# A change to a kernel

A Trainium2 kernel in raw Bass. Each change is traced through the code before it is run; then its result is given, and at the end why.

## The inputs

From the reference program:

~~~python
D_MODEL = 1024
BATCH = 1
SEQ = 512
DEPTH = 1
DEC_BATCH = 8
DEC_SEQ = 16
PAST_LEN = 128
CHUNK = 64
Q_BLOCK = 128
N_MIXERS = 2
SB_HEADS = 16
SB_HEAD_DIM = D_MODEL // SB_HEADS
RW_HEAD_DIM = 64
RW_HEADS = D_MODEL // RW_HEAD_DIM
DECAY_LORA = 64
AAA_LORA = 64
GATE_LORA = 160
N_EXPERTS = 16
N_GROUPS = 4
EXPERTS_PER_GROUP = N_EXPERTS // N_GROUPS
TOP_K = 2
D_EXPERT = 512
NORM_EPS = 1e-6
LNX_EPS = 64e-5
kernel_name = 'hybrid_stickbreak_rwkv7_grouped_moe_stream_step'
_drawn_inputs = setup_inputs
def setup_inputs(seed: int = 0) -> dict:
    key = jax.random.key(seed)
    ks = iter(jax.random.split(key, 48))
    f32 = jnp.float32
    nrm = lambda shape, scale: jax.random.normal(next(ks), shape, f32) * scale
    D = D_MODEL
    return {
        'x_prompt': nrm((BATCH, SEQ, D), 1.0),
        'x_sample': nrm((DEC_BATCH, DEC_SEQ, D), 1.0),
        'cache_sb_k': nrm((DEC_BATCH, PAST_LEN, SB_HEADS, SB_HEAD_DIM), 1.0),
        'cache_sb_v': nrm((DEC_BATCH, PAST_LEN, SB_HEADS, SB_HEAD_DIM), 1.0),
        'state_rw_wkv': nrm((DEC_BATCH, RW_HEADS, RW_HEAD_DIM, RW_HEAD_DIM), 0.5),
        'state_rw_shift': nrm((DEC_BATCH, 1, D), 1.0),
        'c_prompt': nrm((BATCH, D), 1.0),
        'c_sample': nrm((DEC_BATCH, D), 1.0),
        'ada_w': nrm((DEPTH, D, 6 * D), 0.5 * D ** -0.5),
        'ada_b': nrm((DEPTH, 6 * D), 0.02),
        'norm_mix_g': 1.0 + nrm((DEPTH, D), 0.02),
        'norm_ffn_g': 1.0 + nrm((DEPTH, D), 0.02),
        'final_norm_g': 1.0 + nrm((D,), 0.02),
        'sb_w_qkv': nrm((D, 3 * D), D ** -0.5),
        'sb_w_o': nrm((D, D), D ** -0.5),
        'rw_mu': jax.random.uniform(next(ks), (6, D), f32, 0.0, 1.0),
        'rw_w_r': nrm((D, D), D ** -0.5),
        'rw_w_k': nrm((D, D), D ** -0.5),
        'rw_w_v': nrm((D, D), D ** -0.5),
        'rw_w0': jax.random.uniform(next(ks), (D,), f32, -5.0, 0.0),
        'rw_w1': nrm((D, DECAY_LORA), D ** -0.5),
        'rw_w2': nrm((DECAY_LORA, D), 0.5 * DECAY_LORA ** -0.5),
        'rw_a0': nrm((D,), 0.3),
        'rw_a1': nrm((D, AAA_LORA), D ** -0.5),
        'rw_a2': nrm((AAA_LORA, D), 0.5 * AAA_LORA ** -0.5),
        'rw_g1': nrm((D, GATE_LORA), D ** -0.5),
        'rw_g2': nrm((GATE_LORA, D), GATE_LORA ** -0.5),
        'rw_k_k': 0.85 + nrm((D,), 0.02),
        'rw_k_a': 1.0 + nrm((D,), 0.02),
        'rw_r_k': nrm((RW_HEADS, RW_HEAD_DIM), 0.1),
        'rw_lnx_g': 1.0 + nrm((D,), 0.02),
        'rw_lnx_b': nrm((D,), 0.02),
        'rw_w_o': nrm((D, D), D ** -0.5),
        'router_w': nrm((D, N_EXPERTS), D ** -0.5),
        'router_bias': nrm((N_EXPERTS,), 0.01),
        'exp_w_gate': nrm((DEPTH, N_EXPERTS, D, D_EXPERT), D ** -0.5),
        'exp_w_up': nrm((DEPTH, N_EXPERTS, D, D_EXPERT), D ** -0.5),
        'exp_w_down': nrm((DEPTH, N_EXPERTS, D_EXPERT, D), D_EXPERT ** -0.5),
    }
def setup_inputs(seed=0):
    import zlib
    import numpy as np
    out = dict(_drawn_inputs(seed))
    spreads = {}
    factors = {'norm_mix_g': 3.01, 'final_norm_g': 2.883}
    for name, (base, spread) in spreads.items():
        noise = np.random.default_rng([zlib.crc32(name.encode()), seed]).standard_normal(out[name].shape)
        drawn = base * np.exp(spread * noise) if base else spread * noise
        out[name] = __import__('jax').numpy.asarray(drawn.astype(out[name].dtype))
    for name, factor in factors.items():
        out[name] = (out[name] * factor).astype(out[name].dtype)
    return out
~~~

## The kernel

This version passes the check below. Parts that the changes do not touch are left out, as marked.

~~~python
from contextlib import ExitStack
import concourse.bass as bass
from concourse import mybir
F32 = mybir.dt.float32
I32 = mybir.dt.int32
BF16 = mybir.dt.bfloat16
F32R = mybir.dt.float32r
ALU = mybir.AluOpType
ACT = mybir.ActivationFunctionType
AX_X = mybir.AxisListType.X
P = 128
D = 1024
KD = D // P
SEQ = 512
NS = 8
SS = 16
# ... lines 17 to 20 left out
NTP = SEQ // P
# ... lines 22 to 24 left out
NPAIR = H // 2
CW = 32
NG4 = P // CW
ADW = 512
# ... lines 29 to 32 left out
FE = 512
# ... lines 34 to 40 left out
def build(nc, io, ctx):
    def sb(name, shape, dt=F32, c=ctx):
        return c.enter_context(nc.sbuf_tensor(name, shape, dt))
    def next_place():
        return -(-nc.sbuf_base // 32) * 32
    def sem(name):
        return ctx.enter_context(nc.semaphore(name))
# ... lines 48 to 50 left out
    ident = sb("ident", [P, P])
# ... lines 52 to 67 left out
    mod_rows = sb("mod_rows", [P, 8, ADW], c=phase_a)
# ... lines 69 to 96 left out
    ZC = 6 * 512
    ZH = ZC // 2
    ew_at = next_place()
    ew_t = sb("ew_t", [P, ZC], c=phase_a)
    ew_a = sb("ew_a", [P, ZC], c=phase_a)
    ew_w = sb("ew_w", [P, ZC], c=phase_a)
    rows_lo = nc.alloc_sbuf_tensor_at("rows_lo", [P, 6, ADW], F32R, offset=mod_rows_at, align_bytes=32)
    rows_hi = nc.alloc_sbuf_tensor_at("rows_hi", [P, 6, ADW], F32R, offset=ew_at, align_bytes=32)
    ada_w11 = nc.alloc_sbuf_tensor_at("ada_w11", [P, KD, ADW], F32, offset=h_T_at, align_bytes=32)
    ada_w3 = nc.alloc_sbuf_tensor_at("ada_w3", [P, KD, ADW], F32, offset=ew_at + 4 * (ZC + 2 * D), align_bytes=32)
    c_rows = mod_rows[:, 6:8, :].rearrange("p a n -> p (a n)")
    c_tmp = mod_rows[:, 4:6, :].rearrange("p a n -> p (a n)")
    in_rows = v_T[0:64, 0:P]
    xs = [ew_t[:, 0:1024], ew_t[:, 1024:2048], ew_t[:, 2048:3072], ew_a[:, 0:1024], ew_a[:, 1024:2048]]
# ... lines 111 to 176 left out
    UK = KD // RING
# ... lines 178 to 211 left out
    z = ctx.enter_context(nc.psum_tensor("z", [P, ZC], F32))
    fill_ps = ctx.enter_context(nc.psum_tensor("fill_ps", [P, 2, 512], F32))
    turned_pick = z[:, 2048:2048 + NT * P]
    def zb(b, a=0, e=512):
        return z[:, 512 * b + a:512 * b + e]
    def backwards(buf, first, n):
        return bass.AP(tensor=buf, offset=first + n - 1, ap=[[ZC, P], [-1, n]])
    Q_ROWS = (896, 0, 512, 1024)
    PAST_ROWS = 256
    SEGMENTS = ((1024, 512), (512, 384), (896, P), (0, 256), (256, 256))
    K_ROWS = (0, 512, 1024, 896)
    SELF_T, PAST_T = 1280, 1408
    TURNS = tuple((K_ROWS[kb] + P * (qt - kb), Q_ROWS[qt] + P * kb) for kb in range(NTP) for qt in range(kb, NTP)) \
# ... lines 225 to 265 left out
    mod_T_mm = sem("mod_T_mm")
    ada_mm = sem("ada_mm")
    ada_kept = sem("ada_kept")
    z_ready = sem("z_ready")
    fill_ready = sem("fill_ready")
    fill_kept = sem("fill_kept")
    ada11_loaded = sem("ada11_loaded")
    hidden_set = sem("hidden_set")
    left_ready = sem("left_ready")
# ... lines 275 to 280 stand in the diff
    wT_kept = sem("wT_kept")
    o_ready = sem("o_ready")
    o_kept = sem("o_kept")
    rows_loaded = sem("rows_loaded")
    exp_loaded = [sem(f"{c}_loaded") for c in ("gate", "up", "down")]
    x_slot_loaded = sem("x_slot_loaded")
    second_loaded = sem("second_loaded")
    last_down_loaded = sem("last_down_loaded")
    y_slot_stored = sem("y_slot_stored")
# ... lines 290 to 297 left out
    rows_hi_ready = sem("rows_hi_ready")
    rows_lo_ready = sem("rows_lo_ready")
# ... lines 300 to 356 left out
    def phase_b_sync(sp):
        sp.wait_ge(ada_kept, 4 + NPAIR)
        sp.dma_start(mod_rows[BIAS_ROW:BIAS_ROW + 1, :, :].rearrange("p a n -> p (a n)"),
# ... lines 360 to 396 left out
        first = next_of(0)
        sp.wait_ge(lo_ready, RING)
        fetch_over(0, 0, *first)
        sp.wait_ge(lo_ready, 2 * RING)
        fetch_over(1, 0, *first)
# ... lines 402 to 411 left out
        before = next_of(m, -1)
# ... lines 413 to 428 left out
        for i, t in enumerate(TILES):
            sp.wait_ge(y_ready, i + 1)
            dst = yp_v[:, t, :] if t < NTP else ys_v
            sp.dma_start(dst, early_y[:, t, :]).then_inc(y_stored, 16)
        sp.wait_ge(y_stored, 16 * NT)
    def load_expert(sp, i, e, b, cond):
        more = {} if cond is None else {"cond": cond}
        dst = exp_w[:, bass.ds(b, 1), i * 4096:(i + 1) * 4096].rearrange("p b (k f) -> p b k f", f=(FE, FE, D)[i])
        src = io[("exp_w_gate", "exp_w_up", "exp_w_down")[i]][0].rearrange("e (p k) f -> p e k f", p=P)
        sp.dma_start(dst, src[:, bass.ds(e, 1)], **more).then_inc(exp_loaded[i], 16)
    def load_down(sp, e, cond, ks, done):
        dst = exp_w[:, bass.ds(e % 2, 1), 8192 + ks[0] * D:8192 + ks[0] * D + len(ks) * D].rearrange("p b (k f) -> p b k f", f=D)
        src = io["exp_w_down"][0].rearrange("e (p k) f -> p e k f", p=P)
        sp.dma_start(dst, src[:, bass.ds(e, 1), ks[0]:ks[0] + len(ks)], cond=cond).then_inc(done, 16)
# ... lines 443 to 446 left out
    def hi_unit(act, b, u):
        act.activation(w_hi[:, u % RING, :].unsqueeze(1), raw_unit(b, u), ACT.Copy).then_inc(hi_ready, 1)
    def lo_unit(dve, b, u):
        dve.tensor_tensor(w_lo[:, u % RING, :].unsqueeze(1), raw_unit(b, u), w_hi[:, u % RING, :].bitcast(F32).unsqueeze(1),
                          ALU.subtract).then_inc(lo_ready, 1)
# ... lines 452 to 455 left out
    def phase_b_pool(pool):
# ... lines 457 to 490 left out
        for i, first in enumerate((-2.0 * P, -1.0 * P, -2.0 * P - 1.0)):
# ... lines 492 to 509 left out
        for t in range(NT):
            pool.tensor_scalar(last_pick[:, t, :], lane_f[:, :], last_at[:, t:t + 1], last_gate[:, t:t + 1],
                               ALU.is_equal, ALU.mult).then_inc(pick_ready, 1)
# ... lines 513 to 534 left out
    def rms(act, src, dst, done, count):
        act.activation(sq_tmp[:, :], src, ACT.Square, accum_out=dst).then_inc(sq_ready, 1)
        act.wait_ge(sq_ready, count)
        act.activation(dst, dst, ACT.Sqrt, scale=1.0 / D, bias=eps1[:, 0:1]).then_inc(done, 1)
    def phase_b_act(act):
        act.wait_ge(wo_loaded[1], 16)
        for r, dst in ((1, gate1), (3, shift2)):
            act.wait_ge(rows_mm, r + 1)
            act.activation(dst[:, 1, :], pair_ps(r), ACT.Copy).then_inc(rows_kept_act, 1)
        for k in range(NPAIR):
# ... lines 545 to 548 left out
            act.activation(wo_hi[:, k, :], w_o[:, k, D // 2:D], ACT.Copy).then_inc(wo_hi_ready, 1)
        last = NT - 1
# ... lines 551 to 553 left out
        def keep_h2T(u):
            act.wait_ge(h2T_mm, u + 1)
            act.activation(h_T[:, :, u * P:(u + 1) * P], turned_h2(u).rearrange("p (k c) -> p k c", c=P),
                           ACT.Copy).then_inc(h2T_kept, 1)
        def keep_logits(u):
# ... lines 559 to 561 left out
            act.activation(logits_T[:, :], fill_ps[:, 1, 0:P], ACT.Copy).then_inc(route_kept, 1)
        act.wait_ge(proj_added, NT)
        act.activation(sq_tmp[:, 0:D // 2], x_tok[:, last, 0:D // 2], ACT.Square,
                       accum_out=std2[:, last:NT]).then_inc(sq_ready, 1)
# ... lines 566 to 577 left out
        act.activation(sq_tmp[:, D // 2:D], x_tok[:, last, D // 2:D], ACT.Square,
                       accum_out=std2[:, last:NT]).then_inc(sq_ready, 1)
        act.wait_ge(sq_ready, 2 * NT + 1)
        act.activation(std2[:, last:NT], std2[:, last:NT], ACT.Sqrt, scale=1.0 / D, bias=rstd[:, last:NT]).then_inc(std2_ready, 1)
# ... lines 582 to 584 left out
        for i in range(2):
# ... lines 586 to 588 left out
            act.activation(h_T[:, 4 * i:4 * i + 4, last * P:NT * P],
                           turned_h2(last)[:, 512 * i:512 * i + 512].rearrange("p (k c) -> p k c", c=P),
                           ACT.Copy).then_inc(h2T_kept, 1)
        keep_logits(last)
        act.wait_ge(logits_ready, NT)
        act.activation(s_e[:, :, :], fill_ps[:, 0, 0:NT * NE].rearrange("p (t e) -> p t e", e=NE), ACT.Exp,
                       scale=-1.0).then_inc(sig_exp, 1)
        for r in (6, 7):
            act.wait_ge(rows_mm, r + 1)
            act.activation(gate2[:, r - 6, :], pair_ps(r), ACT.Copy).then_inc(rows_kept_act, 1)
# ... lines 599 to 601 left out
        for c in range(2):
            act.wait_ge(first_mm, c + 1)
            act.activation(x_first[:, 512 * c:512 * c + 512], zb(2 + c), ACT.Copy).then_inc(first_kept, 1)
        act.wait_ge(x_slotT_mm, 1)
        act.activation(x_slotT_hi[:, :, :], z[:, 2048:3072].rearrange("p (k c) -> p k c", c=P),
                       ACT.Copy).then_inc(x_hi_ready, 1)
# ... lines 608 to 610 left out
        act.activation(zero_a[:, :], eps1[:, :], ACT.Sigmoid).then_inc(table_set, 1)
        act.wait_ge(table_set, 2)
        act.activation(zero_a[:, :], eps1[:, :], ACT.Copy).then_inc(y_slot_kept, 1)
        act.wait_ge(y_slot_kept, 1)
        def this_up(j):
# ... lines 616 to 629 left out
            act.activation(sig[:, :], zb(0), ACT.Sigmoid).then_inc(gate_sig, 1)
        def last_down(j):
# ... lines 632 to 634 left out
            act.activation(hidT_hi[:, :, :], fill_ps[:, 0, 0:KS * P].rearrange("p (k c) -> p k c", c=P),
                           ACT.Copy).then_inc(hidT_hi_ready, 1)
# ... lines 637 to 639 left out
        def next_x_hi(j):
            act.wait_ge(x_slotT_mm, j + 2)
            act.wait_ge(unit_used, units_before(j) + 2 * RING)
            act.activation(x_slotT_hi[:, :, :], z[:, 2048:3072].rearrange("p (k c) -> p k c", c=P),
                           ACT.Copy).then_inc(x_hi_ready, 1)
# ... lines 645 to 653 left out
        def keep_y(j):
            act.wait_ge(down_ready, j + 1)
            act.wait_ge(y_slot_stored, 16 * (j + 1))
            act.activation(y_slot[:, :], z[:, 1024:2048], ACT.Copy).then_inc(y_slot_kept, 1)
# ... lines 658 to 664 left out
        with act.Fori(1, m + 1) as j:
            act.wait_ge(table_set, j + 1)
            act.activation(zero_a[:, :], eps1[:, :], ACT.Sigmoid).then_inc(table_set, 1)
# ... lines 668 to 673 left out
        act.activation(zero_a[:, :], eps1[:, :], ACT.Sigmoid).then_inc(table_set, 1)
# ... lines 675 to 683 left out
        act.activation(sig[:, :], zb(0), ACT.Sigmoid).then_inc(gate_sig, 1)
        act.wait_ge(pick_turned, 1)
        act.activation(last_pick_T[:, :], turned_pick, ACT.Copy).then_inc(pick_kept, 1)
# ... lines 687 to 690 left out
        for i, c in enumerate((1, 0)):
            if i:
                act.wait_ge(last_y_kept, 1)
            act.activation(y_slot[:, 512 * c:512 * c + 512], zb(2 + c), ACT.Copy).then_inc(last_y_plain, 1)
# ... lines 695 to 697 left out
    def rest_of_wo(dve, c, k):
        cols = slice(c * D // 2, (c + 1) * D // 2)
        dve.wait_ge(wo_hi_ready, c * NPAIR + k + 1)
        dve.tensor_tensor(wo_lo[:, k, cols], w_o[:, k, cols], wo_hi[:, k, :].bitcast(F32),
                          ALU.subtract).then_inc(wo_lo_ready, 1)
    def keep_rows(dve, rs):
        for r in rs:
            kind, part = r // 2, r % 2
            dve.wait_ge(rows_mm, r + 1)
            if kind == 2:
                dve.wait_ge(rows_loaded, 48)
                dve.scalar_tensor_tensor(out=scale2[:, part, :], in0=pair_ps(r), scalar=1.0, in1=g_ffn[:, :],
                                         op0=ALU.add, op1=ALU.mult).then_inc(rows_kept, 1)
            else:
                dst = {0: gate1, 1: shift2}[kind]
                dve.tensor_copy(dst[:, part, :], pair_ps(r)).then_inc(rows_kept, 1)
    def add_projected(dve, q):
        c, t = divmod(q, NT)
        cols = slice(c * D // 2, (c + 1) * D // 2)
# ... lines 717 to 722 left out
        dve.tensor_tensor(tmp[:, cols], proj_ps(q), gate1[:, t // NTP, cols], ALU.mult).then_inc(proj_kept, 1)
        dve.wait_ge(proj_kept, q + 1)
        dve.tensor_tensor(x_tok[:, t, cols], x_tok[:, t, cols], tmp[:, cols], ALU.add).then_inc(proj_added, 1)
    def phase_b_dve(dve):
# ... lines 727 to 737 left out
        def normed(u, halves):
# ... lines 739 to 742 left out
            for cols in [slice(n * i, n * i + n) for i in range(halves)]:
                step(dve.scalar_tensor_tensor(out=h2_tok[:, u, cols], in0=x_tok[:, u, cols], scalar=rstd[:, u:u + 1],
                                              in1=scale2[:, part, cols], op0=ALU.mult, op1=ALU.mult))
                dve.tensor_tensor(h2_tok[:, u, cols], h2_tok[:, u, cols], shift2[:, part, cols], ALU.add).then_inc(h2_ready, 1)
# ... lines 747 to 830 left out
        dve.tensor_tensor(x_slotT_lo[:, :, :], z[:, 2048:3072].rearrange("p (k c) -> p k c", c=P),
                          x_slotT_hi[:, :, :].bitcast(F32), ALU.subtract).then_inc(x_slotT_kept, 1)
# ... lines 833 to 835 left out
        def gate_of(r, src):
            step(dve.tensor_tensor(r_tmp[:, :, :], src[:, :, :], row_f[:, :, r:r + 1].to_broadcast([P, NT, NE]), ALU.is_equal))
            step(dve.tensor_tensor(r_tmp[:, :, :], r_tmp[:, :, :], s_e[:, :, :], ALU.mult))
# ... lines 839 to 842 left out
        step(dve.tensor_tensor(s_e[:, :, :], s_e[:, :, :], tok1[:, :].unsqueeze(2).to_broadcast([P, NT, NE]), ALU.mult))
        gate_of(0, sel)
        def keep_slotT(j):
            rows_T = z[:, 2048:3072].rearrange("p (k c) -> p k c", c=P)
            dve.wait_ge(x_hi_ready, j + 1)
            dve.tensor_tensor(x_slotT_lo[:, :, :], rows_T, x_slotT_hi[:, :, :].bitcast(F32),
                              ALU.subtract).then_inc(x_slotT_kept, 1)
# ... lines 850 to 859 left out
        def keep_split_hidT(j):
            whole = fill_ps[:, 0, :].rearrange("p (k c) -> p k c", c=P)
            dve.wait_ge(hidT_hi_ready, j + 1)
            dve.tensor_copy(hidT[:, KS:KF, :], whole[:, KS:KF, :])
            dve.tensor_tensor(hidT_lo[:, :, :], whole[:, 0:KS, :], hidT_hi[:, :, :].bitcast(F32),
                              ALU.subtract).then_inc(hidT_kept, 1)
        def keep_hidT(j):
            dve.wait_ge(hidT_mm, j + 1)
            dve.tensor_copy(hidT[:, :, :], fill_ps[:, 0, :].rearrange("p (k c) -> p k c", c=P)).then_inc(hidT_kept, 1)
        def gate_by_sig(j):
            dve.wait_ge(gate_sig, j + 1)
            dve.tensor_tensor(sig[:, :], sig[:, :], zb(0), ALU.mult).then_inc(sig_step, 1)
        def keep_hid(j):
            dve.wait_ge(sig_step, j + 1)
            dve.wait_ge(unit_used, units_before(j) + 2 * RING)
            dve.tensor_tensor(hid[:, :], sig[:, :], zb(1), ALU.mult).then_inc(hid_ready, 1)
# ... lines 876 to 900 left out
        def gated_y(buf, t, r, done):
            dve.wait_ge((early_gathered, gathered)[r][t], 16)
            dve.scalar_tensor_tensor(out=buf[:, t, :], in0=buf[:, t, :], scalar=gates12[:, t, r:r + 1],
                                     in1=gate2[:, t // NTP, :], op0=ALU.mult, op1=ALU.mult).then_inc(done, 1)
# ... lines 905 to 913 left out
        def finish(i):
# ... lines 915 to 917 left out
            dve.scalar_tensor_tensor(out=early_y[:, t, :], in0=last_ps(i) if i else x_tok[:, t, :], scalar=rstd[:, t:t + 1],
                                     in1=g_fin, op0=ALU.mult, op1=ALU.mult).then_inc(y_ready, 1)
# ... lines 920 to 936 left out
        for c in range(2):
            if c:
                dve.wait_ge(last_y_plain, 1)
            dve.tensor_tensor(y_last[:, 512 * c:512 * c + 512], zb(2 + c), gate2[:, 0, 512 * c:512 * c + 512],
                              ALU.mult).then_inc(last_y_kept, 1)
# ... lines 942 to 947 left out
        dve.tensor_tensor(late_y[:, NT - 1, :], last_ps(0), gate2[:, 1, :], ALU.mult).then_inc(sample_step, 1)
# ... lines 949 to 962 left out
    def proj_ps(q):
        return fill_ps[:, q, :] if q < 2 else zb(q % 4)
    def project_out(pe, q, ks=range(NPAIR)):
        def acc(lhsT, rhs, start=False, stop=False):
            return pe.matmul(proj_ps(q), lhsT, rhs, start=start, stop=stop, skip_group_check=True)
        c, t = divmod(q, NT)
        if 2 <= q < 4:
            pe.wait_ge(rows_kept_act, 2)
        elif 4 <= q < 6:
            pe.wait_ge(rows_kept, 4)
        elif q >= 6:
            pe.wait_ge(proj_kept, q - 3)
        toks = slice(t * P, (t + 1) * P)
        for k in ks:
            if t == 0:
                pe.wait_ge(wo_lo_ready, c * NPAIR + k + 1)
                if c == 0:
                    pe.wait_ge(o_lo_ready, k + 1)
            acc(o_hi[:, k, toks], wo_hi[:, k, :], start=(k == 0))
            acc(o_hi[:, k, toks], wo_lo[:, k, 512 * c:512 * c + 512])
            mm = acc(o_lo[:, k, toks], wo_hi[:, k, :], stop=(k == NPAIR - 1))
            if q == NT - 1 and k < NPAIR - 1:
                mm.then_inc(wo_used, 1)
        if NPAIR - 1 in ks:
            mm.then_inc(proj_ready, 1)
    def turned_h2(u):
        return z[:, 0:1024] if u == NT - 1 else z[:, 2048:3072]
    def last_ps(i):
        if i == 2:
            return fill_ps[:, :, :].rearrange("p a n -> p (a n)")
        b = (0, 4, None, 2, 0)[i]
        return z[:, 512 * b:512 * b + 1024]
    def phase_b_pe(pe):
        def acc(out, lhsT, rhs, start=False, stop=False):
            return pe.matmul(out, lhsT, rhs, start=start, stop=stop, skip_group_check=True)
        def spread(r):
            kind, part = r // 2, r % 2
            for c in range(2):
                j, out = 2 * kind + c, pair_ps(r)[:, 512 * c:512 * c + 512]
                if kind < 3:
                    pe.wait_ge(rows_lo_ready, j + 1)
                    acc(out, sel_tok_r[:, part, :], rows_hi[:, j, :], start=True)
                    mm = acc(out, sel_tok_r[:, part, :], rows_lo[:, j, :], stop=True)
                else:
                    mm = acc(out, sel_tok_r[:, part, :].bitcast(F32), mod_rows[:, j, :], start=True, stop=True)
            mm.then_inc(rows_mm, 1)
        pe.wait_ge(ada_kept, 4 + NPAIR)
        pe.wait_ge(bias_loaded, 16)
# ... lines 1011 to 1018 stand in the diff
        spread(3)
        project_out(pe, 0, range(NPAIR - 2, NPAIR))
        project_out(pe, 1, range(NPAIR - 2, NPAIR))
        pe.wait_ge(rows_kept_act, 1)
        spread(4)
        pe.wait_ge(rows_kept, 2)
        spread(5)
        def turn_h2(u, ks=range(KD)):
# ... lines 1027 to 1033 left out
            for k in ks:
                mm = pe.transpose(turned_h2(u)[:, k * P:(k + 1) * P], h2_tok[:, u, k * P:(k + 1) * P], ident[:, :])
            mm.then_inc(h2T_mm, 1)
        def route(u):
# ... lines 1038 to 1040 left out
            for k in range(KD):
# ... lines 1042 to 1044 left out
                mm = acc(fill_ps[CW * g:CW * g + CW, 1, 0:P], router_w[:, k, :],
                         h_T[:, k, u * P:(u + 1) * P], start=(k < NG4), stop=(k >= NG4))
            mm.then_inc(route_mm, 1)
        def sum_route(u):
            pe.wait_ge(route_kept, u + 1)
            acc(fill_ps[:, 0, NE * u:NE * (u + 1)], logits_T[:, :], expert_sel[:, :],
                start=(u == 0), stop=True).then_inc(logits_ready, 1)
        for q in range(2, NT + 3):
            project_out(pe, q)
        turn_h2(0)
        project_out(pe, NT + 3)
        turn_h2(1)
        route(0)
        project_out(pe, NT + 4, range(4))
# ... lines 1059 to 1061 left out
        project_out(pe, NT + 4, range(4, NPAIR))
# ... lines 1063 to 1076 left out
        for t in range(NT + 1):
            for u in range(min(t, NT - 1) + 1):
                mm = acc(fill_ps[:, 1, NE * t:NE * (t + 1)], before_b[:, :] if u == t else ones_b[:, :],
                         chosen_b[:, u, :], start=(t == 0), stop=(u == min(t, NT - 1)))
        mm.then_inc(places_mm, 1)
        def turn_slot(src):
            for k in range(KD):
                mm = pe.transpose(z[:, 2048 + k * P:2048 + (k + 1) * P], src[:, :].rearrange("p (c k) -> p k c", k=KD)[:, k, :],
                                  ident[:, :])
            mm.then_inc(x_slotT_mm, 1)
        pe.wait_ge(rows_kept_act, 4)
        for c in range(2):
            for t in range(NT):
                pe.wait_ge(first_ready, t + 1)
                mm = acc(zb(2 + c), first_pick[:, t, :], h2_tok[:, t, 512 * c:512 * c + 512], start=(t == 0), stop=(t == NT - 1))
# ... lines 1092 to 1094 left out
        def half_in(j, i, us=range(RING)):
            for u in us:
                pe.wait_ge(lo_ready, units_before(j) + i * RING + u + 1)
                ks = range(UK * u, UK * (u + 1))
                for k in ks:
                    cols = slice((k - UK * u) * FE, (k - UK * u + 1) * FE)
                    acc(zb(i), x_slotT_hi[:, k, :], w_hi[:, u, cols], start=(k == 0))
                    acc(zb(i), x_slotT_hi[:, k, :], w_lo[:, u, cols])
                if i == 0 and u == 0:
                    pe.wait_ge(x_slotT_kept, j + 1)
                for k in ks:
                    cols = slice((k - UK * u) * FE, (k - UK * u + 1) * FE)
                    mm = acc(zb(i), x_slotT_lo[:, k, :], w_hi[:, u, cols], stop=(k == KD - 1))
                mm.then_inc(unit_used, 1)
        def turn_hid(j):
            pe.wait_ge(hid_ready, j + 2)
            for k in range(KF):
                mm = pe.transpose(fill_ps[:, 0, k * P:(k + 1) * P], hid[:, :].rearrange("p (c k) -> p k c", k=KF)[:, k, :], ident[:, :])
# ... lines 1113 to 1116 left out
        def split_out(j):
# ... lines 1118 to 1121 left out
            for k in range(KS):
                pe.wait_ge(lo_ready, units_before(j) + 2 * RING + k + 1)
                for c in range(2):
                    cols = slice(c * 512, c * 512 + 512)
                    acc(zb(2 + c), hidT_hi[:, k, :], w_hi[:, k, cols], start=(k == 0))
                    acc(zb(2 + c), hidT_hi[:, k, :], w_lo[:, k, cols])
                    mm = acc(zb(2 + c), hidT_lo[:, k, :], w_hi[:, k, cols])
                mm.then_inc(unit_used, 1)
            for k in range(KS, KF):
                for c in range(2):
                    mm = acc(zb(2 + c), hidT[:, k, :],
                             exp_w[:, bass.ds(b, 1), 8192 + k * D + c * 512:8192 + k * D + (c + 1) * 512], stop=(k == KF - 1))
            mm.then_inc(down_ready, 1)
        def out(j):
# ... lines 1136 to 1139 left out
            for c in range(2):
                for k in range(KF):
                    mm = acc(zb(2 + c), hidT[:, k, :],
# ... lines 1143 to 1162 left out
        for t in range(NT):
            pe.wait_ge(pick_ready, t + 1)
            mm = pe.transpose(turned_pick[:, t * P:(t + 1) * P], last_pick[:, t, :], ident[:, :])
# ... lines 1166 to 1176 left out
        def last_rows(i):
# ... lines 1178 to 1180 left out
            for c in (0, 1) if i else (1, 0):
                cols = slice(512 * c, 512 * c + 512)
# ... lines 1183 to 1186 left out
                mm = acc(last_ps(i)[:, cols], last_pick_T[:, t * P:(t + 1) * P], (y_last if i else y_slot)[:, cols],
                         start=True, stop=(i == 0))
            return mm
        def other_rows(i):
# ... lines 1191 to 1195 left out
            for src in (x_tok, late_y) if i < 3 else (x_tok,):
                for c in range(2):
                    cols = slice(512 * c, 512 * c + 512)
                    mm = acc(last_ps(i)[:, cols], ident[:, :], src[:, TILES[i], cols], stop=(src is not x_tok or i >= 3))
# ... lines 1200 to 1216 left out
    def _(sp):
# ... lines 1218 to 1226 left out
        def load_pair(p, first):
            if not first:
# ... lines 1229 to 1231 left out
            if not first:
# ... lines 1233 to 1243 left out
        sp.wait_ge(ada_mm, 1)
# ... lines 1245 to 1247 left out
        def serve_pair(p, more, last_loads=False):
# ... lines 1249 to 1251 left out
            if more:
                load_pair(p + 2, False)
            if last_loads:
                sp.wait_ge(fill_ready, (NPAIR - 1) * FILLS + 4)
                sp.dma_start(w_o[:, :, 0:D // 2], wo_v[:, :, 0:D // 2]).then_inc(wo_loaded[0], 16)
                sp.dma_start(ada_w11[:, :, :], ada_v[:, :, 11 * ADW:12 * ADW]).then_inc(ada11_loaded, 16)
# ... lines 1258 to 1260 left out
            if not last_loads:
                sp.wait_ge(ada_mm, p + 5)
# ... lines 1263 to 1269 left out
    def _(pool):
        pool.memset(ident[:, :], 0.0).then_inc(consts_set, 1)
# ... lines 1272 to 1279 left out
        pool.affine_select(out=ident[:, :], in_=ident[:, :], compare_op=ALU.not_equal, fill=1.0, base=0,
# ... lines 1281 to 1289 left out
            pool.affine_select(out=sel_tok[:, 1, :], in_=sel_tok[:, 1, :], compare_op=ALU.not_equal, fill=1.0,
                               base=-CW * g - 1, pattern=[[-1, NS], [0, SS]],
                               channel_multiplier=1).then_inc(consts_set, 1)
        pool.wait_ge(consts_set, 10 + 3 * NG4)
        pool.affine_select(out=sel_tok[:, :, :], in_=sel_tok[:, :, :], compare_op=ALU.not_equal, fill=1.0,
                           base=-BIAS_ROW, pattern=[[0, 2], [0, P]], channel_multiplier=1).then_inc(consts_set, 1)
        pool.affine_select(out=hidden[:, 3, :], in_=hidden[:, 3, :], compare_op=ALU.is_gt, fill=HIDDEN, base=0,
                           pattern=[[-1, P]], channel_multiplier=1).then_inc(hidden_set, 1)
        pool.wait_ge(hidden_set, 1)
# ... lines 1299 to 1306 stand in the diff
        act.wait_ge(c_loaded, 80)
        act.activation(c_tmp[0:NC, :], c_rows[0:NC, :], ACT.Sigmoid).then_inc(silu_sig, 1)
        act.wait_ge(x_loaded, 32)
        for t in range(NT):
            act.activation(x_sq, x_tok[:, t, :], ACT.Square, accum_out=rstd[:, t:t + 1]).then_inc(sq_ready, 1)
            act.wait_ge(sq_ready, t + 1)
        act.wait_ge(consts_set, 8)
        act.activation(rstd[:, :], rstd[:, :], ACT.Sqrt, scale=1.0 / D, bias=eps1[:, 0:1]).then_inc(std_ready, 1)
        for t in range(NT):
            act.wait_ge(rstd_ready, 1)
            act.activation(xs[t], x_tok[:, t, :], ACT.Copy, scale=rstd[:, t:t + 1]).then_inc(xs_ready, 1)
        def split_w(p, cs=range(3)):
            for c in cs:
                act.wait_ge(wqkv_loaded[c], 16 * (p + 1))
                act.activation(wp_hi[:, c], w_pair[:, c], ACT.Copy).then_inc(wp_hi_ready, 1)
        act.wait_ge(ada_mm, 3)
        split_w(0, [0])
        for k in range(KD):
            act.wait_ge(hT_ready, k + 1)
            act.activation(h_hi[:, k, 0:SEQ], h_T[:, k, 0:SEQ], ACT.Copy).then_inc(h_hi_ready, 1)
        split_w(0, [1, 2])
        act.wait_ge(hT_ready, KD + 2 * KD)
        act.activation(h_hi[:, :, SEQ:TOK], h_T[:, :, SEQ:TOK], ACT.Copy).then_inc(h_hi_ready, 1)
        split_w(1)
        act.preload_act_table(ACT.Sigmoid)
        def attend(p, split, last=False):
            heads = (slice(0, ZH), slice(ZH, ZC))
            def round_o(ks):
                for k in ks:
                    act.activation(o_hi[:, k, :], o_T[:, k, :], ACT.Copy).then_inc(o_hi_ready, 1)
            def round_wo(ks):
                for k in ks:
                    act.activation(wo_hi[:, k, :], w_o[:, k, 0:D // 2], ACT.Copy).then_inc(wo_hi_ready, 1)
# ... lines 1340 to 1358 stand in the diff
                round_wo((NPAIR - 2, NPAIR - 1))
                act.wait_ge(bias_loaded, 16)
                for j in range(6):
                    act.activation(rows_hi[:, j, :], mod_rows[:, j, :], ACT.Copy).then_inc(rows_hi_ready, 1)
            act.wait_ge(o_ready, p + 1)
            act.activation(o_T[:, bass.ds(p, 1), 0:SEQ], zb(0).unsqueeze(1), ACT.Copy)
            act.activation(o_T[:, bass.ds(p, 1), SEQ:TOK], zb(1, 0, P).unsqueeze(1), ACT.Copy).then_inc(o_kept, 1)
            if split:
                split_w(p + 2)
            if last:
                for k in (NPAIR - 2, NPAIR - 1):
                    act.wait_ge(o_kept, k + 2)
                    act.activation(o_hi[:, k, :], o_T[:, k, :], ACT.Copy).then_inc(o_hi_ready, 1)
# ... lines 1372 to 1374 left out
        attend(NPAIR - 1, False, last=True)
        phase_b_act(act)
    @block.vector
    def _(dve):
        dve.wait_ge(silu_sig, 1)
        dve.tensor_tensor(c_rows[0:NC, :], c_rows[0:NC, :], c_tmp[0:NC, :], ALU.mult).then_inc(silu_ready, 1)
        dve.wait_ge(setup_T, 1)
        dve.wait_ge(consts_set, 8)
        dve.tensor_copy(c_T[:, :, 0:NC], fill_ps[:, 0, 0:KD * NC].rearrange("p (k c) -> p k c", c=NC)).then_inc(setup_T_used, 1)
        dve.tensor_copy(ada_bT[:, :], fill_ps[:, 0, 128:128 + 6 * KD]).then_inc(setup_T_used, 1)
        dve.tensor_copy(norm_gT[:, :], fill_ps[:, 0, 128 + 6 * KD:128 + 8 * KD]).then_inc(setup_T_used, 1)
        dve.wait_ge(consts_set, 10)
        dve.tensor_copy(ident_b[:, :], ident[:, :]).then_inc(ident_b_ready, 1)
        dve.wait_ge(std_ready, 1)
        dve.reciprocal(rstd[:, :], rstd[:, :]).then_inc(rstd_ready, 1)
        for j in range(4):
            dve.wait_ge(ada_mm, j + 1)
            dve.tensor_copy(mod_rows[:, j, :], fill_ps[:, 1, :]).then_inc(ada_kept, 1)
        dve.wait_ge(mod_T_mm, 1)
        dve.tensor_tensor(mod_T[:, :, :], fill_ps[:, 0, 0:2 * KD * NC].rearrange("p (k c) -> p k c", c=NC),
                          ada_bT[:, 0:2 * KD].unsqueeze(2).to_broadcast([P, 2 * KD, NC]), ALU.add).then_inc(small_dve, 1)
        dve.wait_ge(small_dve, 1)
        dve.scalar_tensor_tensor(out=scale_T[:, :, :], in0=mod_T[:, KD:2 * KD, :], scalar=1.0,
                                 in1=norm_gT[:, 0:KD].unsqueeze(2).to_broadcast([P, KD, NC]),
                                 op0=ALU.add, op1=ALU.mult).then_inc(modT_ready, 1)
        dve.wait_ge(modT_ready, 1)
        def split_w(p, cs=range(3)):
            for c in cs:
                dve.wait_ge(wp_hi_ready, 3 * p + c + 1)
                dve.tensor_tensor(wp_lo[:, c], w_pair[:, c], wp_hi[:, c].bitcast(F32), ALU.subtract).then_inc(wp_lo_ready, 1)
        for k in range(KD + 1):
            if k < KD:
                dve.wait_ge(xsT_ready, k + 1)
                dve.tensor_scalar(h_T[:, k, 0:SEQ], zb(k % 6), scale_T[:, k, 0:1], mod_T[:, k, 0:1],
                                  ALU.mult, ALU.add).then_inc(hT_ready, 1)
            if k == 1:
                split_w(0, [0])
            if k >= 1:
                dve.wait_ge(h_hi_ready, k)
                dve.tensor_tensor(h_lo[:, k - 1, 0:SEQ], h_T[:, k - 1, 0:SEQ], h_hi[:, k - 1, 0:SEQ].bitcast(F32),
                                  ALU.subtract).then_inc(h_lo_ready, 1)
        split_w(0, [1, 2])
        def keep(p, f):
            dve.wait_ge(fill_ready, p * FILLS + fill_place(f) + 1)
            src = zb(4) if f == 8 else fill_ps[:, f % 2, :]
            blocks = src.rearrange("p (s k) -> p s k", k=P)
            if f == 0:
                ins = dve.tensor_scalar(q_T[:, 0:SEQ], src, SCALE, None, ALU.mult)
            elif f == 1:
                ins = dve.tensor_copy(k_T[:, 0:SEQ], src)
            elif f == 2:
                ins = dve.tensor_copy(v_T[:, :], src)
# ... lines 1427 to 1436 left out
            elif f == 8:
                dve.tensor_scalar(q_T[:, SEQ:TOK], src[:, 0:P], SCALE, None, ALU.mult)
                for e in range(2):
                    cols = src[:, 0:P].rearrange("p (g e i) -> p g e i", e=2, i=SS)[:, :, e, :]
                    dst = q_eo[:, e, :].rearrange("p (g e i) -> p g e i", e=2, i=SS)[:, :, e, :]
                    dve.tensor_scalar(dst, cols, SCALE, None, ALU.mult)
                ins = dve.tensor_copy(k_T[:, SEQ:TOK], src[:, P:2 * P])
            ins.then_inc(fill_kept, 1)
        keep(0, 0)
        for a in range(2):
            ks = slice(4 * a, 4 * a + 4)
            hs = h_T[:, ks, SEQ:TOK]
            dve.wait_ge(xsT_ready, KD + 1 + a)
            for k in range(4 * a, 4 * a + 4):
                hv = h_T[:, k, SEQ:TOK].rearrange("p (s q) -> p s q", q=SS)
                src = zb(2 + a, 128 * (k % 4), 128 * (k % 4) + 128).rearrange("p (s q) -> p s q", q=SS)
                dve.tensor_tensor(hv, src, scale_T[:, k, 1:NC].unsqueeze(2).to_broadcast([P, NS, SS]),
                                  ALU.mult).then_inc(hT_ready, 1)
# ... lines 1455 to 1458 left out
                              ALU.add).then_inc(hT_ready, 1)
        dve.wait_ge(h_hi_ready, KD + 1)
        dve.tensor_tensor(h_lo[:, :, SEQ:TOK], h_T[:, :, SEQ:TOK], h_hi[:, :, SEQ:TOK].bitcast(F32),
                          ALU.subtract).then_inc(h_lo_ready, 1)
        def keep_slice(p, src):
            dve.wait_ge(ada_mm, p + 5)
            dve.tensor_copy(mod_rows[:, bass.ds(p, 1), :], src.unsqueeze(1)).then_inc(ada_kept, 1)
        def rest_of_o(k):
            dve.wait_ge(o_hi_ready, k + 1)
# ... lines 1468 to 1475 stand in the diff
                ins.then_inc(scanned, 1)
            def weigh(h):
# ... lines 1478 to 1492 stand in the diff
            if more:
                for f in (2, 3, 4, 5, 8):
                    keep(p + 1, f)
                dve.wait_ge(kv_stored, 64 * (p + 1))
                dve.wait_ge(o_ready, p + 1)
                for f in (6, 7):
# ... lines 1499 to 1513 stand in the diff
            keep(0, f)
        dve.tensor_copy(zero_f[:, :], eps1[:, :]).then_inc(o_kept, 1)
        split_w(1)
        dve.wait_ge(consts_set, 11 + 3 * NG4)
        dve.tensor_copy(sel_tok_r[:, :, :], sel_tok[:, :, :]).then_inc(sel_ready, 1)
        with dve.Fori(0, NPAIR - 2) as p:
            attend(p, True, True)
        attend(NPAIR - 2, True, False)
        attend(NPAIR - 1, False, False)
        phase_b_dve(dve)
    @block.tensor
    def _(pe):
        def ada_slice(src, out):
            for k in range(KD):
                g = k % NG4
                mm = pe.matmul(out[CW * g:CW * g + CW, :], c_T[:, k, :], src[:, k, :],
                               start=(k < NG4), stop=(k >= NG4), skip_group_check=True)
            return mm
        def transposes(srcs, out):
            for i, s in enumerate(srcs):
                mm = pe.transpose(out[:, i * P:(i + 1) * P], s, ident[:, :])
# ... lines 1535 to 1538 left out
        for k in range(KD):
            pe.transpose(fill_ps[:, 0, k * NC:(k + 1) * NC], c_rows[0:NC, k * P:(k + 1) * P], ident[0:NC, 0:NC])
        pe.transpose(fill_ps[:, 0, 128:128 + 64], in_rows, ident[0:64, 0:64]).then_inc(setup_T, 1)
        def slice_by_channel(j):
            pe.wait_ge(ada_kept, j + 1)
            for k in range(4 * j, 4 * j + 4):
                mm = pe.matmul(fill_ps[:, 0, k * NC:(k + 1) * NC], mod_rows[:, j, (k % 4) * P:(k % 4 + 1) * P],
# ... lines 1546 to 1548 left out
        for j in range(4):
            pe.wait_ge(ada_loaded[j], 16)
            if j >= 1:
                pe.wait_ge(ada_kept, j)
            ada_slice(ada_w[:, j] if j < 3 else ada_w3, fill_ps[:, 1, :]).then_inc(ada_mm, 1)
            if j >= 1:
                slice_by_channel(j - 1)
            if j in (1, 2):
                pe.wait_ge(xs_ready, NT)
                for k in range(3 * j - 3, 3 * j):
                    transposes([xs[t][:, k * P:(k + 1) * P] for t in range(NTP)], zb(k)).then_inc(xsT_ready, 1)
        slice_by_channel(3).then_inc(mod_T_mm, 1)
        for k in (6, 7):
            pe.wait_ge(hT_ready, k - 5)
            transposes([xs[t][:, k * P:(k + 1) * P] for t in range(NTP)], zb(k % 6)).then_inc(xsT_ready, 1)
        def project(p, f, first=False):
            out = fill_ps[:, f % 2, :]
            if f == 0 and not first:
                pe.wait_ge(fill_kept, p * FILLS - 1)
            elif f == 1 and not first:
                pe.wait_ge(fill_kept, p * FILLS)
            elif f == 8:
                out = zb(4)
                if not first:
# ... lines 1573 to 1576 left out
            if f < 3:
                pe.wait_ge(wp_lo_ready, 3 * p + f + 1)
                for k in range(KD):
                    if first and f == 0:
# ... lines 1581 to 1585 left out
            elif f == 3:
                if first:
# ... lines 1588 to 1596 left out
            elif f < 8:
                src = (k_T, v_T)[f - 6]
                mm = transposes([src[:, t * P:(t + 1) * P] for t in range(NTP)], out)
# ... lines 1600 to 1606 left out
        def scores(p):
            pe.wait_ge(fill_kept, p * FILLS + 7)
            pe.wait_ge(o_kept, p + 1)
            def score(h, at, queries, keys, start=False):
                d = slice(HD * h, HD * h + HD)
                at += h * ZH
                return acc(z[:, at:at + keys.stop - keys.start], q_T[d, queries], k_T[d, keys], start=start)
            for h in range(2):
                score(h, Q_ROWS[3], slice(3 * P, SEQ), slice(0, SEQ), True)
            for h in range(2):
                score(h, Q_ROWS[2], slice(2 * P, 3 * P), slice(0, 3 * P), True)
            for h in range(2):
                score(h, Q_ROWS[0], slice(0, P), slice(0, P))
            pe.wait_ge(ada_kept, p + 4)
            for h in range(2):
                score(h, Q_ROWS[1], slice(P, 2 * P), slice(0, 2 * P), True)
            for h in range(2):
                score(h, PAST_ROWS + P, slice(SEQ, TOK), slice(SEQ, TOK))
            for e in range(2):
                for g in range(NG4):
                    for h in range(2):
                        d, at, own = slice(HD * h, HD * h + HD), h * ZH + PAST_ROWS, slice(CW * g, CW * g + CW)
                        acc(z[own, at:at + P], q_eo[d, e, own], past_kT[d, 2 * g + e, :])
            pe.wait_ge(ident_b_ready, 1)
            pe.wait_ge(hidden_set, 2)
            for h in range(2):
                for at, lo, hi in ((Q_ROWS[3] + 3 * P, 0, 1), (Q_ROWS[2] + 2 * P, 0, 2), (Q_ROWS[1] + P, 1, 4)):
                    at += h * ZH
# ... lines 1635 to 1645 stand in the diff
            pe.wait_ge(past_v_loaded, 16 * (p + 1))
            for kb in range(NTP):
                for h in range(2):
                    src = h * ZH + K_ROWS[kb]
                    n = SEQ - kb * P
                    acc(z[HD * h:HD * h + HD, kb * P:SEQ], v_tok[:, kb, HD * h:HD * h + HD],
                        ew_w[:, src:src + n], start=(kb == 0))
            for h in range(2):
                acc(z[HD * h:HD * h + HD, 512:640], v_tok[:, NTP, HD * h:HD * h + HD],
                    ew_w[:, h * ZH + SELF_T:h * ZH + SELF_T + P], start=True)
            for s in range(NS):
                for h in range(2):
                    c = h * ZH + PAST_T + SS * s
                    mm = acc(z[HD * h:HD * h + HD, 512 + SS * s:512 + SS * (s + 1)],
                             past_v[:, s, HD * h:HD * h + HD], ew_w[:, c:c + SS])
            mm.then_inc(o_ready, 1)
        def modulate(p):
            pe.wait_ge(ada_loaded[0], 16 * (p + 2))
            ada_slice(ada_w[:, 0], zb(3)).then_inc(ada_mm, 1)
        def attend(p, more):
            scores(p)
            if more:
                for f in range(3):
                    project(p + 1, f)
                turn_w(p, 0)
                turn_w(p, 1)
                for f in (3, 4, 5, 8):
                    project(p + 1, f)
                values(p)
                for f in (6, 7):
                    project(p + 1, f)
                modulate(p)
# ... lines 1678 to 1688 stand in the diff
            pe.wait_ge(hT_ready, 3 + a)
            transposes([xs[NTP][:, k * P:(k + 1) * P] for k in range(4 * a, 4 * a + 4)],
                       zb(2 + a)).then_inc(xsT_ready, 1)
        for f in (1, 2, 3, 4, 5, *LATE_FILLS):
            project(0, f, first=True)
        with pe.Fori(0, NPAIR - 2) as p:
            attend(p, True)
        attend(NPAIR - 2, True)
        attend(NPAIR - 1, False)
# ... lines 1698 to 1703 left out
def kernel(**inputs):
# ... lines 1705 to 1709 left out
    for name in _INS:
        a = _np.ascontiguousarray(inputs[name])
        arrays[f"in_{name}"] = a
        io[name] = nc.dram_tensor(f"in_{name}", a.shape, mybir.dt.from_np(a.dtype), kind="ExternalInput").ap()
    for name, shape in _OUTS.items():
        io[name] = nc.dram_tensor(f"out_{name}", shape, F32, kind="ExternalOutput").ap()
# ... lines 1716 to 1719 left out
~~~

## The check

Each version is built for the chip and then run in the instruction-level simulator with its race detector on. The run must end, and the outputs must be finite and agree with the reference within bounds. A version can fail by a data race, a semaphore race, a deadlock, NaN or inf, wrong values, a read of memory that it has not written, or a refusal by the build. The simulator fills memory that was never written with NaN and refuses most reads of bytes that still belong to an earlier tile.

## Change 1, to the kernel above

~~~diff
--- before.py
+++ after.py
@@ -275,6 +275,9 @@
     take_ready = sem("take_ready")
     scanned = sem("scanned")
     ident_b_ready = sem("ident_b_ready")
+    left_begun = sem("left_begun")
+    w_begun = sem("w_begun")
+    wT_rest_kept = sem("wT_rest_kept")
     sel_ready = sem("sel_ready")
     w_ready = sem("w_ready")
     wT_mm = sem("wT_mm")
@@ -1011,8 +1014,8 @@
         pe.wait_ge(sel_ready, 1)
         spread(0)
         spread(1)
-        project_out(pe, 0, range(4, NPAIR - 2))
-        project_out(pe, 1, range(NPAIR - 2))
+        project_out(pe, 0, range(3, NPAIR - 2))
+        project_out(pe, 1, range(2, NPAIR - 2))
         pe.wait_ge(o_kept, 1 + NPAIR)
         spread(2)
         pe.wait_ge(rows_kept, 1)
@@ -1299,8 +1302,6 @@
         own = hidden[:, 3, :].rearrange("p (s j) -> p s j", s=NS)
         pool.affine_select(out=own, in_=own, compare_op=ALU.is_ge, fill=HIDDEN, base=SS - 1,
                            pattern=[[SS, NS], [0, SS]], channel_multiplier=-1).then_inc(hidden_set, 1)
-        for k in range(NPAIR):
-            rest_of_wo(pool, 0, k)
         phase_b_pool(pool)
     @block.scalar
     def _(act):
@@ -1340,19 +1341,26 @@
             if last:
                 act.wait_ge(fill_ready, NPAIR * FILLS)
                 act.wait_ge(o_kept, NPAIR - 1)
-                round_o(range(2))
+                round_o(range(4))
                 act.wait_ge(wo_loaded[0], 16)
                 act.wait_ge(ada_mm, 3 + NPAIR)
                 round_wo(range(2))
             act.wait_ge(z_ready, p + 1)
-            for a in heads:
-                act.activation(ew_a[:, a], z[:, a], ACT.Sigmoid, scale=-1.0).then_inc(left_ready, 1)
-            for a in heads:
+            for h, a in enumerate(heads):
+                if last and h == 0:
+                    act.activation(ew_a[:, 1024:ZH], z[:, 1024:ZH], ACT.Sigmoid, scale=-1.0).then_inc(left_begun, 1)
+                    act.activation(ew_a[:, 0:1024], z[:, 0:1024], ACT.Sigmoid, scale=-1.0).then_inc(left_ready, 1)
+                else:
+                    act.activation(ew_a[:, a], z[:, a], ACT.Sigmoid, scale=-1.0).then_inc(left_ready, 1)
                 act.activation(ew_t[:, a], z[:, a], ACT.Sigmoid).then_inc(take_ready, 1)
             if last:
-                round_o(range(2, NPAIR - 2))
-                round_wo(range(2, NPAIR - 2))
+                act.wait_ge(ada_mm, 4 + NPAIR)
+                act.activation(mod_rows[:, NPAIR - 1, :], zb(0), ACT.Copy).then_inc(ada_kept, 1)
+                round_o(range(4, NPAIR - 2))
             for h, a in enumerate(heads):
+                if last and h == 1:
+                    round_wo(range(2, NPAIR - 2))
+                    a = slice(ZH, ZH + 1024)
                 act.wait_ge(wT_mm, 2 * p + h + 1)
                 act.activation(ew_w[:, a], z[:, a], ACT.Copy).then_inc(wT_kept, 1)
             if last:
@@ -1468,8 +1476,13 @@
             dve.tensor_tensor(o_lo[:, k, :], o_T[:, k, :], o_hi[:, k, :].bitcast(F32), ALU.subtract).then_inc(o_lo_ready, 1)
         def attend(p, more, split):
             def scan(h):
-                dve.wait_ge(left_ready, 2 * p + h + 1)
-                for first, n in SEGMENTS:
+                if h == 0 and not more:
+                    dve.wait_ge(left_begun, 1)
+                else:
+                    dve.wait_ge(left_ready, 2 * p + h + 1)
+                for i, (first, n) in enumerate(SEGMENTS):
+                    if i == 1 and h == 0 and not more:
+                        dve.wait_ge(left_ready, 2 * p + h + 1)
                     first += h * ZH
                     ins = dve.tensor_tensor_scan(backwards(ew_a, first, n), backwards(ew_a, first, n), zeros[:, 0:n], 1.0,
                                                  ALU.mult, ALU.add)
@@ -1478,15 +1491,21 @@
                 a, b = h * ZH, h * ZH + ZH - 1
                 dve.wait_ge(take_ready, 2 * p + h + 1)
                 dve.wait_ge(scanned, 2 * p + h + 1)
+                if h == 1 and not more:
+                    mid = ZH + 1024
+                    dve.tensor_tensor(ew_t[:, mid:b], ew_t[:, mid:b], ew_a[:, mid + 1:b + 1], ALU.mult).then_inc(w_begun, 1)
+                    b = mid
                 dve.tensor_tensor(ew_t[:, a:b], ew_t[:, a:b], ew_a[:, a + 1:b + 1], ALU.mult).then_inc(w_ready, 1)
             if not more:
+                for k in range(4):
+                    rest_of_o(k)
                 for k in range(2):
-                    rest_of_o(k)
+                    rest_of_wo(dve, 0, k)
             scan(0)
-            scan(1)
+            weigh(0)
             if more:
                 keep(p + 1, 0)
-            weigh(0)
+            scan(1)
             if more:
                 keep(p + 1, 1)
             weigh(1)
@@ -1499,15 +1518,26 @@
                     keep(p + 1, f)
                 keep_slice(p, zb(3))
             else:
-                keep_slice(p, fill_ps[:, 1, :])
-                for k in range(2, NPAIR - 2):
+                def rest_of_rows(js):
+                    for j in js:
+                        dve.wait_ge(rows_hi_ready, j + 1)
+                        dve.tensor_tensor(rows_lo[:, j, :], mod_rows[:, j, :], rows_hi[:, j, :].bitcast(F32),
+                                          ALU.subtract).then_inc(rows_lo_ready, 1)
+                rest_of_wo(dve, 0, 2)
+                dve.wait_ge(wT_mm, 2 * p + 2)
+                cols = slice(ZH + 1024, ZC)
+                dve.tensor_copy(ew_w[:, cols], z[:, cols]).then_inc(wT_rest_kept, 1)
+                rest_of_wo(dve, 0, 3)
+                for k in (4, 5):
                     rest_of_o(k)
-                for j in range(6):
-                    dve.wait_ge(rows_hi_ready, j + 1)
-                    dve.tensor_tensor(rows_lo[:, j, :], mod_rows[:, j, :], rows_hi[:, j, :].bitcast(F32),
-                                      ALU.subtract).then_inc(rows_lo_ready, 1)
+                rest_of_rows(range(2))
+                for k in range(4, NPAIR - 2):
+                    rest_of_wo(dve, 0, k)
+                rest_of_rows(range(2, 4))
                 for k in (NPAIR - 2, NPAIR - 1):
                     rest_of_o(k)
+                    rest_of_wo(dve, 0, k)
+                rest_of_rows(range(4, 6))
             if split:
                 split_w(p + 2)
         for f in (1, 2, 3, 4, 5, *LATE_FILLS):
@@ -1635,11 +1665,13 @@
                     mm = acc(z[:, at:at + P * (hi - lo)], ident_b[:, :],
                              hidden[:, lo:hi, :].rearrange("p a n -> p (a n)"), stop=True)
             mm.then_inc(z_ready, 1)
+        def turn_blocks(h, turns):
+            for dst, src in turns:
+                mm = pe.transpose(z[:, h * ZH + dst:h * ZH + dst + P], ew_t[:, h * ZH + src:h * ZH + src + P], ident[:, :])
+            return mm
         def turn_w(p, h):
             pe.wait_ge(w_ready, 2 * p + h + 1)
-            for dst, src in TURNS:
-                mm = pe.transpose(z[:, h * ZH + dst:h * ZH + dst + P], ew_t[:, h * ZH + src:h * ZH + src + P], ident[:, :])
-            mm.then_inc(wT_mm, 1)
+            turn_blocks(h, TURNS).then_inc(wT_mm, 1)
         def values(p):
             pe.wait_ge(wT_kept, 2 * p + 2)
             pe.wait_ge(fill_kept, (p + 1) * FILLS)
@@ -1678,11 +1710,20 @@
                 return
             pe.wait_ge(fill_kept, NPAIR * FILLS)
             project_out(pe, 0, range(2))
+            project_out(pe, 1, range(2))
+            pe.wait_ge(take_ready, 2 * p + 1)
             pe.wait_ge(ada11_loaded, 16)
-            ada_slice(ada_w11, fill_ps[:, 1, :]).then_inc(ada_mm, 1)
-            turn_w(p, 0)
-            turn_w(p, 1)
-            project_out(pe, 0, range(2, 4))
+            ada_slice(ada_w11, zb(0)).then_inc(ada_mm, 1)
+            pe.wait_ge(w_ready, 2 * p + 1)
+            turn_blocks(0, [t for t in TURNS if t[0] >= 512])
+            pe.wait_ge(ada_kept, 4 + NPAIR)
+            turn_blocks(0, [t for t in TURNS if t[0] < 512]).then_inc(wT_mm, 1)
+            pe.wait_ge(w_begun, 1)
+            turn_blocks(1, [t for t in TURNS if t[1] >= 1024])
+            pe.wait_ge(w_ready, 2 * p + 2)
+            turn_blocks(1, [t for t in TURNS if t[1] < 1024]).then_inc(wT_mm, 1)
+            project_out(pe, 0, range(2, 3))
+            pe.wait_ge(wT_rest_kept, 1)
             values(p)
         project(0, 0, first=True)
         for a in range(2):
~~~

### Trace

1. The hunks, in order.
- New semaphores `left_begun`, `w_begun`, `wT_rest_kept`.
- `phase_b_pe`: q=0 resumes at k=3, q=1 at k=2.
- GpSimd: the eight `rest_of_wo(pool, 0, k)` go.
- ScalarE `attend`: `round_o(range(4))` early; sigmoids interleaved per head; last pair's head 0 split at 1024; new copy `zb(0)` to `mod_rows[:, NPAIR - 1, :]`; head-1 `ew_w` copy cut to 1024 columns.
- VectorE `scan`: split wait for the last pair.
- VectorE `weigh`: last head 1 split at `mid`; order becomes scan 0, weigh 0, scan 1, weigh 1; `rest_of_wo` moved here.
- VectorE tail: `keep_slice(p, fill_ps[:, 1, :])` goes; new copy of `z[:, ZH+1024:ZC]`.
- TensorE: `turn_blocks` factored out.
- TensorE last pair: early `project_out(pe, 1, range(2))`, slice 11 into `zb(0)`, transposes split.

2. Numbers. NPAIR = 8 (H's line is left out; 16 heads), last p = 7, ZH = 1536. Head 0 is banks 0-2 of `z`, head 1 banks 3-5. `proj_ps(0)` and `proj_ps(1)` are the two `fill_ps` banks. NT = 5 from the five `xs`.

3. Projection coverage. q=0 gets k = 0,1 | 2 | 3,4,5 | 6,7 and q=1 gets 0,1 | 2..5 | 6,7, each k once, `start` only at k=0. Both banks stay open to the end; slice 11 left `fill_ps[:, 1]`, and no printed line writes either bank in between. Early q=1 has t=1 and no waits of its own, but follows q=0's waits `wo_lo_ready` 1,2 and `o_lo_ready` 1,2 on the same queue. Its bank is free by `pe.wait_ge(fill_kept, NPAIR * FILLS)`.

4. Counts. `wo_lo_ready`: VectorE now issues k = 0,1, 2, 3, 4,5, 6,7 in order, a single incrementer. `wo_hi_ready`: ScalarE gives 0,1 then 2..5 then 6,7, matching waits k+1. `o_hi_ready`: 0..3, 4,5, 6,7; `rest_of_o` runs 0..3, 4,5, 6,7. `ada_kept`: VectorE gives 4 + 7 = 11; ScalarE adds the 12th = `4 + NPAIR`. Can the two engines' increments swap? ScalarE's copy follows `z_ready` 8, and `scores(7)` holds `pe.wait_ge(ada_kept, p + 4)` = 11 before it, so 11 is met first. `ada_mm`: 4 + 7 + 1 = 12, the value ScalarE waits for.

5. Interleaving for p < 7. ScalarE order is left0, take0, left1, take1; `left_ready` and `take_ready` each still reach 2p+1 then 2p+2. `turn_w(p, 0)` writes banks 0-2 after `w_ready` 2p+1, which follows `take_ready` 2p+1, so both head-0 reads are done. ScalarE may be reading banks 3-5 then: different banks. `weigh(0)` reads `ew_a[1:1536]`, clear of head 1. `ew_t` column 1535 stays unweighted as `b = ZH - 1` always left it. The `keep(p+1, 0)` now sits after `weigh(0)`, which needs only `z_ready`; TensorE's `project(p+1, 2)` may wait on that keep, yet nothing in `weigh(0)` waits on TensorE beyond scores. No cycle.

6. Split scan, p = 7. Segment 0 is (1024, 512): `ew_a[1024:1536]`, exactly what `left_begun` signals. Segments 1-4 cover 0:1024 and wait `left_ready` 15. Disjoint, in place, closed.

7. Split weigh, head 1. mid = 2560, b = 3071: first op writes `ew_t[2560:3071]` from `ew_a[2561:3072]`; second writes `ew_t[1536:2560]` from `ew_a[1537:2561]`. The union equals the old range. The `w_begun` transposes read sources ≥ 1024: `Q_ROWS[3] + P*kb` = 1024..1408, inside the first op. Destinations are `K_ROWS[kb] + P*(3-kb)` = 384, 768, 1152, 896, in banks 3-5, free since `weigh(1)` waited `take_ready` 16. The two extra turns (rest of `TURNS` left out) read below 1024 by the layout of `PAST_ROWS`.

8. Bank 0 reuse. `ada_slice(ada_w11, zb(0))` waits `take_ready` 15, the last ScalarE read of head-0 scores. ScalarE copies it after `ada_mm` 12. Meanwhile TensorE transposes destinations ≥ 512: 512, 640, 768, 896, 1024, 1152, 1280, 1408, banks 1-2 only. Destinations 0..384 wait `ada_kept` 12. The fp32 PSUM to fp32 SBUF Copy is legal on ScalarE. Row 7 of `mod_rows` is `c_rows`, long consumed, and the removed `keep_slice` wrote the same bytes. The sync engine's `sp.wait_ge(ada_kept, 4 + NPAIR)` orders the bias DMA after it.

9. Split `ew_w` copy. ScalarE reads `z[1536:2560]`, banks 3,4; VectorE reads `z[2560:3072]`, bank 5. Both wait `wT_mm` 16. The Trainium skill's "PSUM — Partial Sum Buffer" says two engines collide on one bank and quadrant even for reads; here the cut lies on 2560 = 5·512, a bank edge. `values(7)` waits `wT_kept` 16 and `wT_rest_kept` 1. Is `ew_w[2560:3072]` still read by `values(6)`? `wT_mm` 16 comes from a later PE instruction, and "TensorE: Matmul & The Clock Gate" states matmuls end in program order. `ada_w3` aliases `ew_a` (offset 5120 floats), not `ew_w`.

10. Deadlock, p = 7. VectorE start needs `o_hi_ready` 4 and `wo_hi_ready` 2, given by ScalarE before `z_ready`. `round_o(range(4))` is covered by `o_kept` ≥ 7, meaning pairs 0..5 kept. TensorE q=0 k=0,1 is then served. ScalarE: sigmoids, `ada_mm` 12 (needs `take_ready` 15, already given), copy, `wT_mm` 15, `round_wo(2..5)`, `wT_mm` 16. VectorE's `rest_of_wo(dve, 0, 2)` waits `wo_hi_ready` 3, which follows `wT_mm` 15 and comes before ScalarE's wait on 16. `project_out(pe, 0, range(2, 3))` needs `wo_lo_ready` 3 and `o_lo_ready` 3, both available. `wT_rest_kept` follows. `rest_of_rows(0,1)` needs `rows_hi_ready`, given after `round_wo(6,7)` and `bias_loaded`, before `o_ready`. TensorE `spread(0)`, `spread(1)` need `rows_lo_ready` 2; k=3..5 need `wo_lo_ready` 6, issued next. `spread(2)`, `spread(3)` need 4, issued before `rest_of_o(6)`. k=6,7 come after `o_hi_ready` 7,8. `spread(4)` needs 6, last. Every wait has an earlier producer.

11. `rows_hi` aliases `ew_t` (offset `ew_at`, 6·512 floats). Its writes follow ScalarE's wait `wT_mm` 16, which rides the last transpose, after all reads of `ew_t`. VectorE's writes of `ew_t` precede `w_ready` 16, hence that too. `rows_lo` aliases `mod_rows` rows 0-5, same bytes as before, behind `rows_hi_ready`.

12. Removed GpSimd block. Its waits were `wo_hi_ready` 1..8, which held `phase_b_pool` back until late in pair 7. GpSimd now enters phase B early. The opening lines 457-490 are left out, so whether they carry their own waits for buffers aliasing phase A cannot be read; no printed line shows an unguarded write. The placements of `o_hi`, `o_lo`, `wo_lo` are also left out: `o_hi[2:4]` and `o_lo[2:4]` are now written earlier, under the waits that already guarded k = 0,1 (`fill_ready` at `NPAIR * FILLS`), and `wo_lo` k=0,1 at the same signal as before.

13. Weighing. No printed line yields a race, a miscount or a cycle. The riskiest new access is the matmul into `zb(0)` amid head 0's scores and transposes, closed before by `pe.wait_ge(take_ready, 2 * p + 1)` and after by `pe.wait_ge(ada_kept, 4 + NPAIR)`. The remaining doubt is the unseen start of `phase_b_pool` and the unseen aliases, which could hide a data race. The forecast is a pass.

Verdict before the run: it passes the check (chance of passing: 66 in 100).

### Result

The version passed the check. It also gave the right result on a Trainium2 chip.

## Why change 1 passed

A near version failed with a data race:

~~~text
PsumBankConflict: PSUM bank conflict (core 0): Activation READ(z) and the earlier DVE READ(z) both use PSUM bank 4, partitions 0-31, and nothing orders them: the earlier instruction is DVE instruction #295 and engine Activation is only synchronized with DVE instructions through #293.
Prior Instruction I-1877 : DVE TensorCopy wait:S[wT_mm]>=16 out=[dt.float32@ew_w_set+2304:[[3072, 128], [1, 768]]] in=[dt.float32@z_set+2304:[[3072, 128], [1, 768]]]  update:S[wT_rest_kept]++1
[cut]
~~~

From that version to this one:

~~~diff
--- before.py
+++ after.py
@@ -1361,5 +1361,5 @@
                 if last and h == 1:
                     round_wo(range(2, NPAIR - 2))
-                    a = slice(ZH, ZH + ZH // 2)
+                    a = slice(ZH, ZH + 1024)
                 act.wait_ge(wT_mm, 2 * p + h + 1)
                 act.activation(ew_w[:, a], z[:, a], ACT.Copy).then_inc(wT_kept, 1)
@@ -1526,5 +1526,5 @@
                 rest_of_wo(dve, 0, 2)
                 dve.wait_ge(wT_mm, 2 * p + 2)
-                cols = slice(ZH + ZH // 2, ZC)
+                cols = slice(ZH + 1024, ZC)
                 dve.tensor_copy(ew_w[:, cols], z[:, cols]).then_inc(wT_rest_kept, 1)
                 rest_of_wo(dve, 0, 3)
~~~

The weakest place is the last pair's head-1 copy from `z` into `ew_w`, now shared by two engines. ScalarE's `ew_w[:, a]` copy and VectorE's `tensor_copy(ew_w[:, cols], z[:, cols])` both wait only for `wT_mm` to reach 16, so they may run together. The rule comes from the Trainium skill, "PSUM — Partial Sum Buffer": two engines on one bank and quadrant at once collide, reads against reads included, even on disjoint columns. The message enforces the same rule.

The lines that keep it right are `a = slice(ZH, ZH + 1024)` and `cols = slice(ZH + 1024, ZC)`. The cut falls at 1536 + 1024 = 2560 = 5·512, so ScalarE reads banks 3 and 4 and VectorE reads bank 5 alone.

The near version cut at `ZH + ZH // 2` = 2304, inside bank 4 (columns 2048 to 2559). The message names VectorE's side: I-1877, 768 columns from `z_set+2304`, incrementing `wT_rest_kept`. The Activation read is the copy of columns 1536 to 2303, which also reaches bank 4: ScalarE's later reads of `z` wait for `o_ready`, which TensorE gives only after its wait on `wT_rest_kept`. Before the change ScalarE made this whole copy, so no second engine read those banks then. The chip run gave the right result for this version; no chip run of the near version is shown.

The trace in hindsight. Step 9 decided it: the cut at 2560 is a bank edge, with ScalarE on banks 3 and 4 and VectorE on bank 5. One sentence of step 9 is false: `ada_w3` does alias `ew_w`. It holds 8·512 = 4096 floats from offset 5120, so it covers `ew_a` from column 2048 and, from offset 6144, all of `ew_w`. This does no harm, because TensorE reads `ada_w3` only for slice 3, before the first pair's transposes and so before any copy into `ew_w`. Steps 2 and 7 inferred left-out values (H, NT, the last entries of `TURNS`), and the lists of destinations in step 8 rest on that too. Step 12 rested on the left-out opening of `phase_b_pool` and the unprinted placements of `o_hi`, `o_lo` and `wo_lo`. The run with the race detector reported nothing there, which settles those doubts for the check; the chip run gave the right result as well.

To carry over. When a copy out of PSUM is split between ScalarE and VectorE behind the same wait, divide the cut's fp32 column by 512: both parts may share no bank on the same partitions, even though both only read.
